# A change to a kernel

A Trainium2 kernel in raw Bass. Each change is traced through the code before it is run; then its result is given, and at the end why.

## The inputs

From the reference program:

~~~python
D_MODEL = 1024
BATCH = 1
SEQ = 512
DEPTH = 4
N_MIXERS = 4
EPS = 1e-6
CONV_WIDTH = 1024
CONV_K = 3
FOX_HEADS = 8
FOX_HEAD_DIM = 128
FOX_WIDTH = FOX_HEADS * FOX_HEAD_DIM
Q_BLOCK = 128
GDN_HEADS = 8
GDN_HEAD_DIM = 128
GDN_WIDTH = GDN_HEADS * GDN_HEAD_DIM
GDN_CONV_K = 4
GDN_CHUNK = 64
SWA_HEADS = 16
SWA_KV_HEADS = 4
SWA_GROUP = SWA_HEADS // SWA_KV_HEADS
SWA_HEAD_DIM = 64
SWA_WIDTH = SWA_HEADS * SWA_HEAD_DIM
SWA_KV_WIDTH = SWA_KV_HEADS * SWA_HEAD_DIM
WINDOW = 128
ROPE_THETA = 10000.0
N_CONV_LAYERS = (DEPTH + 3) // 4
N_FOX_LAYERS = (DEPTH + 2) // 4
N_GDN_LAYERS = (DEPTH + 1) // 4
N_SWA_LAYERS = DEPTH // 4
DEPTH_2 = 2
N_MIXERS_2 = 2
PLE_DIM = 256
D_FF = 4 * D_MODEL
HG_KDIM = 128
HG_HEADS = D_MODEL // HG_KDIM
HG_VDIM = D_MODEL // HG_HEADS
HG_QK = HG_HEADS * HG_KDIM
HG_V = HG_HEADS * HG_VDIM
HG_CHUNK = 64
N_HGRN = (DEPTH_2 + 1) // 2
MLA_HEADS = 16
MLA_Q_RANK = 384
MLA_KV_RANK = 256
MLA_NOPE = 128
MLA_ROPE = 64
MLA_V = 128
ROPE_BASE = 10000.0
def setup_inputs(seed=0):
    out = dict(first_inputs(seed))
    for name, value in second_inputs(seed + 1).items():
        if name != "x":
            out[name + "_2"] = value
    return out
def setup_inputs(seed=0):
    import zlib
    import numpy as np
    out = dict(_drawn_inputs(seed))
    spreads = {}
    factors = {'swa_sinks': 8.0, 'mla_q_norm_2': 5.824}
    for name, (base, spread) in spreads.items():
        noise = np.random.default_rng([zlib.crc32(name.encode()), seed]).standard_normal(out[name].shape)
        drawn = base * np.exp(spread * noise) if base else spread * noise
        out[name] = __import__('jax').numpy.asarray(drawn.astype(out[name].dtype))
    for name, factor in factors.items():
        out[name] = (out[name] * factor).astype(out[name].dtype)
    return out
~~~

## The kernel

This version passes the check below. Parts that the changes do not touch are left out, as marked.

~~~python
import math
from contextlib import ExitStack
import concourse.bass as bass
import numpy as np
from concourse import mybir
F32 = mybir.dt.float32
F32R = mybir.dt.float32r
I32 = mybir.dt.int32
ALU = mybir.AluOpType
ACT = mybir.ActivationFunctionType
AX = mybir.AxisListType
P = 128
S = 512
D = 1024
DT = D // P
EPS = 1e-6
NEG = -1.0e30
SLOTS = 4
AHEAD = SLOTS - 1
# ... lines 20 to 45 left out
    c["from"] = np.tile(np.where(k[:, None] >= k[None, :], 1.0, 0.0), (2, 1))
# ... lines 47 to 90 left out
FIRST_JOB = {}
N_JOBS = 0
for _name, _n in JOBS:
    FIRST_JOB[_name] = N_JOBS
# ... lines 95 to 109 left out
FIRST_SQUARE, STAT_NO, STAT_SIZE, _t = {}, {}, {}, 0
for _k, (_name, _n, _f) in enumerate(STATS):
    FIRST_SQUARE[_name], STAT_NO[_name], STAT_SIZE[_name] = _t, _k, (_n, _f)
    _t += _n
MSTEPS = [("hg", DT), ("mlp0", 4 * DT), ("ple0", DT), ("mla", 2 * DT), ("mlp1", 4 * DT), ("ple1", DT)]
M_DONE = {name: sum(n for _, n in MSTEPS[:k + 1]) for k, (name, _) in enumerate(MSTEPS)}
NTH_PLE = {name: k for k, name in enumerate(name for name, _ in MSTEPS if name.startswith("ple"))}
XSTEPS = ["load", "conv", "fox", "gdn", "swa", "final", "hg", "mlp0", "ple0", "mla", "mlp1", "ple1"]
X_DONE = {name: (k + 1) * DT for k, name in enumerate(XSTEPS)}
SUMMED = {"conv": "load", "fox": "conv_out", "gdn": "fox_out", "swa": "gdn_out", "hg": "swa_out", "final": "swa_squares",
          "hg_post": "hg_out", "mlp0": "hg_tiles", "mlp0_post": "mlp0_out", "ple0_post": "ple0_gate", "mla": "ple0_tiles",
          "mla_q": "mla_in", "mla_kv": "mla_in", "mla_post": "mla_outb", "mlp1": "mla_tiles", "mlp1_post": "mlp1_out",
          "ple1_post": "ple1_gate"}
SUMMED_BY = {phase: stage for stage, phase in SUMMED.items()}
# ... lines 124 to 134 left out
class Chain:
    def __init__(self, eng, sem):
        self.eng, self.sem, self.base, self.k = eng, sem, 0, 0
# ... lines 138 to 140 left out
    def wait(self):
        self.eng.wait_ge(self.sem, self.base + self.k)
    def enter(self, i, per):
        self.entry = self.base + self.k
        self.base, self.k, self.per = self.entry + i * per, 0, per
    def leave(self, trips):
        assert self.k == self.per, (self.k, self.per)
        self.base, self.k = self.entry + trips * self.per, 0
def at(buf, i, n=None):
    return buf[:, bass.ds(i, 1), :].rearrange("p a n -> p (a n)")
def hybrid_stack(nc, weights, x_t, p_t, consts, masks, params, positions, positions_2, sinks, out):
# ... lines 152 to 159 left out
    with ctx:
        def sb(name, shape, dt=F32):
            return ctx.enter_context(nc.sbuf_tensor(name, shape, dt))
# ... lines 163 to 167 left out
        def sem(name):
            if name not in sems:
                sems[name] = ctx.enter_context(nc.semaphore(name))
            return sems[name]
        K = Names()
        K.nc, K.sem, K.cols, K.out, K.weights, K.x_t, K.p_t, K.masks = nc, sem, cols, out, weights, x_t, p_t, masks
        K.consts_in, K.params_in, K.positions, K.positions_2, K.sinks_in = consts, params, positions, positions_2, sinks
        K.const, K.const_r = both("const", [P, n_const])
        K.param = sb("param", [P, n_params])
        K.sinks = sb("sink_rows", [P, 16])
        K.hg_cols = sb("hg_columns", [P, 2 * DT])
        K.raw = sb("weights_raw", [P, SLOTS, D])
        K.w_hi = sb("weights_high", [P, SLOTS, D], F32R)
        K.w_lo = sb("weights_low", [P, SLOTS, D], F32R)
        K.X = sb("residual", [P, DT, S])
        K.M = sb("mixed", [P, DT, S])
        K.act_hi = sb("activations_high", [P, 2 * DT, S], F32R)
        K.act_lo = sb("activations_low", [P, 2 * DT, S], F32R)
        K.ident_r = sb("ident_r", [P, P], F32R)
        K.mask_r = sb("mask_r", [P, 2 * P], F32R)
        K.sel_r = sb("select_rows", [P, 2, P], F32R)
        K.sq = sb("squares", [P, 2, S])
        K.rstd, K.rstd_r = both("rstd", [P, S])
        K.root, K.root_r = both("root", [P, S])
        K.y, K.y_r = both("to_split", [P, 2, S])
        K.work = sb("work", [P, WORK])
        K.ps = [ctx.enter_context(nc.psum_tensor(f"bank{k}", [P, S], F32)) for k in range(8)]
        K.job_sems = dict(raw=[sem(f"raw_full{k}") for k in range(SLOTS)], high=sem("weights_high_ready"),
                          low=sem("weights_low_ready"), done=sem("jobs_done"),
                          bank=[sem(f"bank_free{k}") for k in range(SLOTS)])
        def c(name, parts=P):
            a, w = const_cols[name]
            return K.const[0:parts, a:a + w]
        K.c = c
        K.col = lambda name, j: K.param[:, cols[name] + j:cols[name] + j + 1]
        for name in ("constants_in", "x_ready", "y_done", "split_high_done", "split_done",
                     "square_ready", "square_used", "rstd_ready", "vector_steps", "scalar_steps", "stored", "masks_ready", "position", "waits_ended"):
# ... lines 205 to 208 left out
        def _(sync):
# ... lines 210 to 222 left out
            sync.dma_start(K.M[:, 0, 0:2 * P], masks).then_inc(sem("masks_in"), 16)
# ... lines 224 to 264 left out
                dve.sem_inc(K.job_sems["bank"][k], 1)
# ... lines 266 to 268 left out
def weight_high(e, c, i=None):
    js, s, off = e.K.job_sems, c % SLOTS, 0 if i is None else i
    e.eng.wait_ge(js["raw"][s], off * 16 + 16 * (c // SLOTS + 1))
    if c >= SLOTS:
        e.eng.wait_ge(js["done"], off * SLOTS + c - SLOTS + 1)
    e.K.nc.scalar.activation(e.K.w_hi[:, s, :], e.K.raw[:, s, :], ACT.Copy).then_inc(js["high"], 1)
# ... lines 275 to 279 left out
def weight_low(e, c, i=None):
    K, s, off = e.K, c % SLOTS, 0 if i is None else i
    e.eng.wait_ge(K.job_sems["high"], off * SLOTS + c + 1)
    for part in (slice(0, D // 2), slice(D // 2, D)):
# ... lines 284 to 292 left out
def job_wait(e, c, i=None):
    off = 0 if i is None else i
    e.eng.wait_ge(e.K.job_sems["done"], off * SLOTS + c + 1)
def bank_of(e, c):
    return e.K.ps[c % SLOTS]
def release(e, c):
    e.eng.sem_inc(e.K.job_sems["bank"][c % SLOTS], 1)
def job_start(e, c, i=None, halves=2):
    off = 0 if i is None else i
    js = e.K.job_sems
    e.eng.wait_ge(js["low"], off * (2 * SLOTS) + 2 * (c + SLOTS) + halves)
    e.eng.wait_ge(js["bank"][c % SLOTS], off + c // SLOTS + 1)
# ... lines 305 to 307 left out
def product(e, c, dst, tiles, chunk0=0, start=True, stop=True):
    K, s = e.K, c % SLOTS
    for n, t in enumerate(tiles):
        k = chunk0 + n
        wh, wl = K.w_hi[:, s, k * P:(k + 1) * P], K.w_lo[:, s, k * P:(k + 1) * P]
        first, last = start and n == 0, stop and n == len(tiles) - 1
        K.nc.tensor.matmul(dst, wh, K.act_hi[:, t, :], start=first, stop=False)
        K.nc.tensor.matmul(dst, wh, K.act_lo[:, t, :], start=False, stop=False)
        ins = K.nc.tensor.matmul(dst, wl, K.act_hi[:, t, :], start=False, stop=last)
    return ins
# ... lines 318 to 322 left out
def split_wait(e, stage, n):
    e.eng.wait_ge(e.K.sem("split_done"), FIRST_SPLIT[stage] + n)
# ... lines 325 to 331 left out
STAT_BANK = 7
def stat_scalar(e, stage, source, ready):
    K, (n, feats) = e.K, STAT_SIZE[stage]
    for k in range(0 if stage in SUMMED else n):
        t = FIRST_SQUARE[stage] + k
        ready(k)
        if t >= 2:
            e.eng.wait_ge(K.sem("square_used"), t - 1)
        K.nc.scalar.activation(K.sq[:, t % 2, :], source[:, k, :], ACT.Square, scale=feats ** -0.5) \
            .then_inc(K.sem("square_ready"), 1)
    root_scalar(e, stage)
IDLE_BANK = 4
def keep_busy(e, n):
# ... lines 345 to 360 stand in the diff
        e.eng.wait_ge(K.sem("square_ready"), t + 1)
        K.nc.tensor.matmul(K.ps[STAT_BANK][:, :], K.c("ones")[:, 0:P], K.sq[:, t % 2, :],
                           start=k == 0, stop=k == n - 1).then_inc(K.sem("square_used"), 1)
    if n == DT:
        keep_busy(e, 4)
def inverse_root(e, out, tmp, src, bias=None):
    e.steps.step(e.K.nc.scalar.activation(tmp, src, ACT.Ln, bias=e.K.c("eps") if bias is None else bias))
    e.steps.wait()
    return e.K.nc.scalar.activation(out, tmp, ACT.Exp, scale=-0.5)
def root_scalar(e, stage, preload=True):
# ... lines 371 to 377 stand in the diff
    bias = K.c("eps_squared") if stage in ("hg", "mla_q", "mla_kv") else K.c("eps")
    out, tmp = K.rstd[:, :], K.root[:, :]
    if stage in MLA_SUMS:
        out, tmp = K.M[:, MLA_SUMS[stage], :], K.M[:, 5, :]
    if stage == "mla":
        tmp = K.M[:, 5, :]
    inverse_root(e, out, tmp, K.ps[STAT_BANK][:, :], bias).then_inc(K.sem("rstd_ready"), 1)
MLA_SUMS = {"mla_q": 6, "mla_kv": 7}
def square_of(e, stage, k, src):
    K, t = e.K, FIRST_SQUARE[stage] + k
    e.eng.wait_ge(K.sem("square_used"), t - 1)
    K.nc.scalar.activation(K.sq[:, t % 2, :], src, ACT.Square, scale=STAT_SIZE[stage][1] ** -0.5) \
        .then_inc(K.sem("square_ready"), 1)
def sum_square(e, stage, k):
    K, t, v = e.K, FIRST_SQUARE[stage] + k, e.K.nc.vector
    e.eng.wait_ge(K.sem("square_ready"), t + 1)
    e.eng.wait_ge(K.sem("square_used"), t)
    sq, total = K.sq[:, t % 2, :], K.M[:, MLA_SUMS[stage], :] if stage in MLA_SUMS else K.root[:, :]
    if k:
        ins = v.tensor_tensor(total, total, sq, ALU.add)
    elif stage in MLA_SUMS:
        ins = v.scalar_tensor_tensor(total, K.root[:, :], EPS, sq, ALU.mult, ALU.add)
    else:
        ins = v.tensor_copy(total, sq)
    ins.then_inc(K.sem("square_used"), 1)
# ... lines 403 to 405 left out
    K = e.K
# ... lines 407 to 421 left out
    _, name, first = RAW[stage]
# ... lines 423 to 427 left out
    K = e.K
# ... lines 429 to 431 left out
def raw_opening(e, stage, c, sum_at=1):
    K = e.K
    jobs = [job_parts(e, c + r, None, A_TILES, "opened") for r in range(RAW[stage][0])]
    for k in range(EARLY):
        split_wait(e, stage + "_raw", k + 1)
# ... lines 437 to 441 left out
    for parts in jobs:
        for k in range(EARLY, DT):
            split_wait(e, stage + "_raw", k + 1)
            next(parts)
def stat_sum(e, stage):
    K, (n, _) = e.K, STAT_SIZE[stage]
# ... lines 448 to 451 left out
    e.eng.wait_ge(K.sem("square_used"), FIRST_SQUARE[stage] + n)
    total = K.M[:, MLA_SUMS[stage], :] if stage in MLA_SUMS else K.root[:, :]
    K.nc.tensor.matmul(K.ps[STAT_BANK][:, :], K.c("ones")[:, 0:P], total, start=True, stop=True) \
        .then_inc(K.sem("sum_ready"), 1)
def raw_quad(e, c, split, stage=None, tiles=A_TILES):
    jobs = [job_parts(e, c + r, None, tiles) for r in range(4)]
    for k in range(EARLY):
        split_wait(e, split, k + 1)
        for parts in jobs:
            next(parts)
    for r, parts in enumerate(jobs):
        for k in range(EARLY, DT):
            split_wait(e, split, k + 1)
# ... lines 465 to 467 left out
def quad_by_halves(e, c, split, tiles):
    jobs = [job_parts(e, c + r, None, tiles) for r in range(4)]
    for half in (range(DT // 2), range(DT // 2, DT)):
        for parts in jobs:
            for k in half:
                split_wait(e, split, k + 1)
                next(parts)
def renorm_vector(e, stage, c, fix_at=4):
    K, v, order = e.K, e.K.nc.vector, list(RAW).index(stage)
    jobs, split = RAW[stage][0], stage + "_h"
    stat_vector(e, stage)
    for k in range(DT + 1):
# ... lines 480 to 482 left out
        elif k == fix_at:
            for r in range(jobs):
                e.eng.wait_ge(K.sem("opened"), OPENED[stage] + r + 1)
                bank = bank_of(e, c + r)[:, :]
# ... lines 487 to 502 left out
def out_pe(e, phase, split, tiles=B_TILES, skip=0):
    c0 = FIRST_JOB[phase]
# ... lines 505 to 511 left out
class Begun:
    def __init__(self, e, phase, split, n):
        c0 = FIRST_JOB[phase]
        self.e, self.c0, self.split, self.n = e, c0, split, n
        self.parts = [job_parts(e, c0 + r, None, B_TILES) for r in range(n)]
    def chunks(self):
        for parts in self.parts:
            for k in range(HELD):
                split_wait(self.e, self.split, k + 1)
                next(parts)
                yield
    def finish(self):
        split_wait(self.e, self.split, DT)
# ... lines 525 to 528 left out
def ahead_act(e, phase, done=0):
    c0 = FIRST_JOB[phase]
    if SUMMED_BY.get(phase) in RAW:
        for n in range(DT):
            if n >= done:
                weight_high(e, c0 + n + AHEAD)
# ... lines 535 to 545 stand in the diff
        e.eng.wait_ge(K.sem("m_ready"), n + M_DONE[stage[:-5]] - DT + 1)
        source = K.M
    else:
        step = "swa" if stage == "hg" else XSTEPS[XSTEPS.index(stage) - 1]
        e.eng.wait_ge(K.sem("x_ready"), n + X_DONE[step] - DT + 1)
        source = K.X
    e.eng.wait_ge(K.sem("square_used"), n + first - 1)
    K.nc.scalar.activation(K.sq[:, (first + r) % 2, :], at(source, n), ACT.Square, scale=D ** -0.5) \
        .then_inc(K.sem("square_ready"), 1)
def add_square(e, stage, i, r):
    K, n, first = e.K, i * SLOTS + r, FIRST_SQUARE[stage]
    e.eng.wait_ge(K.sem("square_ready"), n + first + 1)
    e.eng.wait_ge(K.sem("square_used"), n + first)
    K.nc.vector.tensor_tensor(K.root[:, :], K.root[:, :], K.sq[:, (first + r) % 2, :], ALU.add) \
        .then_inc(K.sem("square_used"), 1)
def out_residual_dve(e, phase):
    K, c0, v, stage = e.K, FIRST_JOB[phase], e.K.nc.vector, SUMMED_BY[phase]
    e.steps.step(v.memset(K.root[:, :], 0.0))
# ... lines 564 to 566 left out
    for n in range(DT):
        job_wait(e, c0 + n)
        e.steps.step(v.tensor_tensor(K.X[:, n, :], bank_of(e, c0 + n)[:, :], K.X[:, n, :], ALU.add))
        e.steps.wait()
        release(e, c0 + n)
        e.eng.sem_inc(K.sem("x_ready"), 1)
        if stage == "hg":
            sq = K.sq[:, (FIRST_SQUARE[stage] + n) % 2, :]
            e.eng.wait_ge(K.sem("square_ready"), FIRST_SQUARE[stage] + n + 1)
            e.steps.step(v.scalar_tensor_tensor(K.root[:, :], sq, K.hg_cols[:, DT + n:DT + n + 1], K.root[:, :],
                                                ALU.mult, ALU.add))
            e.eng.wait_ge(K.sem("square_used"), FIRST_SQUARE[stage] + n)
            v.tensor_tensor(hg_final(K).sum, hg_final(K).sum, sq, ALU.add).then_inc(K.sem("square_used"), 1)
        else:
            add_square(e, stage, 0, n)
# ... lines 582 to 584 left out
def conv_fix(e, c, r):
    K, b = e.K, conv_buffers(e.K)
    e.eng.wait_ge(K.sem("opened"), OPENED["conv"] + r + 1)
    e.steps.step(K.nc.vector.tensor_tensor(b.opened[r], bank_of(e, c + r)[:, :], K.rstd[:, :], ALU.mult))
    e.steps.wait()
    e.eng.sem_inc(K.job_sems["done"], 1)
    release(e, c + r)
def conv_opening(e, c):
    K, jobs = e.K, [job_parts(e, c + r, None, A_TILES, "opened") for r in range(4)]
    def run(r, tiles):
        for k in tiles:
            split_wait(e, "conv_raw", k + 1)
# ... lines 597 to 608 left out
    c0 = FIRST_JOB["conv"]
# ... lines 610 to 623 left out
def conv_act(e):
    K, b, c0 = e.K, conv_buffers(e.K), FIRST_JOB["conv"]
# ... lines 626 to 629 left out
    def square(*tiles):
        for k in tiles:
            t = FIRST_SQUARE["conv"] + k
            if t >= 2:
                e.eng.wait_ge(K.sem("square_used"), t - 1)
            K.nc.scalar.activation(K.sq[:, t % 2, :], K.X[:, k, :], ACT.Square, scale=D ** -0.5) \
                .then_inc(K.sem("square_ready"), 1)
# ... lines 637 to 655 left out
    job_wait(e, c0 + 3)
# ... lines 657 to 659 left out
    with e.eng.Fori(0, DT - 1) as n:
        i = n + 1
        for r in range(4):
            if r:
                weight_high(e, c0 + r + AHEAD, i)
            if r == 1:
                e.eng.wait_ge(K.sem("conv_u"), i + 1)
                job_wait(e, c0 + 1, i)
                K.nc.scalar.activation(b.c, bank_of(e, c0 + 1)[:, :], ACT.Copy).then_inc(K.sem("conv_c"), 1)
                e.eng.wait_ge(K.sem("conv_c"), i + 1)
                release(e, c0 + 1)
        job_wait(e, c0 + 3, i)
        K.nc.scalar.activation(b.z, bank_of(e, c0 + 3)[:, :], ACT.Silu).then_inc(K.sem("conv_z"), 1)
# ... lines 673 to 678 left out
def conv_dve(e):
    K, b, c0, v = e.K, conv_buffers(e.K), FIRST_JOB["conv"], e.K.nc.vector
# ... lines 681 to 706 left out
    v.tensor_copy(K.mask_r[:, :], K.M[:, 0, 0:2 * P]).then_inc(K.sem("masks_ready"), 1)
# ... lines 708 to 712 left out
    def channel(i, inner, outer, opened):
# ... lines 714 to 716 left out
        if not opened:
            job_wait(e, c0 + 2, i)
# ... lines 719 to 748 left out
    e.eng.wait_ge(e.K.job_sems["bank"][c % SLOTS], off + c // SLOTS + 2)
# ... lines 750 to 775 left out
    K, b, nc, c0 = e.K, fox_buffers(e.K), e.K.nc, FIRST_JOB["fox"]
# ... lines 777 to 826 left out
def fox_act(e):
    K, b, nc, c0, cf = e.K, fox_buffers(e.K), e.K.nc, FIRST_JOB["fox"], FIRST_JOB["fox_f"]
# ... lines 829 to 837 left out
    nc.scalar.activation(b.e[0:H8, :], b.e[0:H8, :], ACT.Ln, bias=K.c("ones")[0:H8, 0:1]).then_inc(K.sem("fox_ln"), 1)
# ... lines 839 to 841 left out
    def head(i, more, first=False):
        for r in range(3):
            job_wait(e, c0 + r, i)
            nc.scalar.activation((b.q, b.k, b.v)[r], bank_of(e, c0 + r)[:, :], ACT.Copy,
                                 scale=P ** -0.5 if r == 0 else 1.0).then_inc(K.job_sems["bank"][(c0 + r) % SLOTS], 1)
# ... lines 847 to 859 left out
        job_wait(e, c0 + 3, i)
        nc.scalar.activation(b.z, bank_of(e, c0 + 3)[:, :], ACT.Silu).then_inc(K.job_sems["bank"][(c0 + 3) % SLOTS], 1)
# ... lines 862 to 871 left out
def fox_dve(e):
    K, b, nc, c0, cf, st = e.K, fox_buffers(e.K), e.K.nc, FIRST_JOB["fox"], FIRST_JOB["fox_f"], e.steps
# ... lines 874 to 882 left out
    job_wait(e, cf)
# ... lines 884 to 895 left out
    st.step(v.tensor_tensor_scan(ncum, K.c("ones")[0:H8, :], x, 0.0, ALU.mult, ALU.add))
# ... lines 897 to 908 left out
    with e.eng.Fori(0, H8) as i:
# ... lines 910 to 938 left out
        v.tensor_tensor(K.y[:, 0, :], K.ps[OUT_BANK][:, :], b.z, ALU.mult).then_inc(K.sem("y_done"), 1)
# ... lines 940 to 943 left out
class Ring:
# ... lines 945 to 953 left out
    def bank(self, use):
        return self.e.K.ps[self.banks[self.find(use)[1]]]
# ... lines 956 to 958 left out
    def claim(self, use, i):
        _, b, k, per = self.find(use)
        self.e.eng.wait_ge(self.free[b], i * per + k + 1)
    def written(self, ins):
        ins.then_inc(self.ready, 1)
# ... lines 964 to 970 left out
def job_with_waits(e, c, i, tiles, split, skip=0):
    parts = job_parts(e, c, i, tiles)
    for k in range(len(tiles)):
        split_wait(e, split, k + 1 + skip)
        next(parts)
def opening(e, c, split, tiles=A_TILES):
    pair = [job_parts(e, c + r, None, tiles) for r in range(2)]
    for k in range(len(tiles)):
        split_wait(e, split, k + 1)
# ... lines 980 to 982 left out
    K, s, dst = e.K, c % SLOTS, bank_of(e, c)[:, :]
# ... lines 984 to 990 left out
        ins = K.nc.tensor.matmul(dst, wl, K.act_hi[:, t, :], start=False, stop=k == len(tiles) - 1)
# ... lines 992 to 1031 left out
def gdn_pe(e):
    K, b, nc, c0, mm = e.K, gdn_buffers(e.K), e.K.nc, FIRST_JOB["gdn"], e.K.nc.tensor.matmul
    ring = Ring(e, "gdn_aux", (4, 5, 6), GDN_USES)
    ident, ones = K.c("ident"), K.c("ones")[:, 0:P]
    raw_opening(e, "gdn", FIRST_JOB["gdn_ba"])
    keys, values = job_parts(e, c0 + 1), job_parts(e, c0 + 2)
    for k in range(DT):
        split_wait(e, "gdn_h", k + 1)
# ... lines 1040 to 1045 left out
        ins = nc.tensor.transpose(K.ps[4][:, c * CH:(c + 1) * CH], block(b.bg, c)[0:CH, :], ident[0:CH, 0:CH])
    ins.then_inc(K.sem("gdn_gates_t"), 1)
    take(values, DT)
    def norm_sum(part, j, c):
        e.eng.wait_ge(K.sem("gdn_square"), j * 2 + part + 1)
        mm(bank_of(e, c)[:, :], ones, b.t[:, part, :], start=True, stop=True).then_inc(K.sem("gdn_norm_sum"), 1)
    gate = job_parts(e, c0 + 3)
# ... lines 1053 to 1057 left out
        def bank(use):
            return ring.bank(use)
# ... lines 1060 to 1190 left out
def gdn_act(e):
    K, b, nc, c0, st = e.K, gdn_buffers(e.K), e.K.nc, FIRST_JOB["gdn"], e.steps
# ... lines 1193 to 1199 left out
    def fetch(r, i=None):
        j, c = (0, c0 + r) if i is None else (i + 1, c0 + 4 + r)
        job_wait(e, c, i)
        act(b.u[:, r, 3:515], bank_of(e, c)[:, :], ACT.Copy).then_inc(K.sem("gdn_fetched"), 1)
# ... lines 1204 to 1218 left out
                .then_inc(K.job_sems["bank"][(c + part) % SLOTS], 1)
# ... lines 1220 to 1230 left out
    job_wait(e, cb)
# ... lines 1232 to 1255 left out
    def head(i, first, more):
# ... lines 1257 to 1260 left out
        for l in range(1, 6):
            ring.wait(f"w{l}", i)
            ring.read(f"w{l}", act(b.w, by_chunk(ring.bank(f"w{l}")[:, 0:NG * CH]), ACT.Copy))
            if l == 1:
                weight_high(e, c0 + 3 + AHEAD, i)
                job_wait(e, c0 + 3, i)
                act(b.z, bank_of(e, c0 + 3)[:, :], ACT.Copy).then_inc(K.job_sems["bank"][(c0 + 3) % SLOTS], 1)
# ... lines 1268 to 1295 left out
        act(b.r, K.ps[7][:, :], ACT.Square, scale=P ** -0.5).then_inc(K.sem("gdn_o_square"), 1)
        act(b.o, K.ps[7][:, :], ACT.Copy, scale=K.col("gdn_norm_w", 0)).then_inc(K.sem("gdn_o_free"), 1)
# ... lines 1298 to 1311 left out
    K, b, nc, c0 = e.K, gdn_buffers(e.K), e.K.nc, FIRST_JOB["gdn"]
# ... lines 1313 to 1329 left out
def gdn_dve(e):
    K, b, nc, c0, st, v = e.K, gdn_buffers(e.K), e.K.nc, FIRST_JOB["gdn"], e.steps, e.K.nc.vector
# ... lines 1332 to 1382 left out
    first = convolutions(0, (0, 1))
    job_wait(e, cb)
# ... lines 1385 to 1404 left out
    v.tensor_copy(b.tok, by_chunk(K.ps[4][:, 0:NG * CH])).then_inc(K.sem("gdn_tok_in"), 1)
# ... lines 1406 to 1523 left out
    last, split = H8 - 1, FIRST_SPLIT["gdn_y"] + H8
# ... lines 1525 to 1538 left out
    K, v = e.K, e.K.nc.vector
# ... lines 1540 to 1563 left out
def rope_sines(e, cos, sin, n_before):
    e.eng.wait_ge(e.K.sem("angles"), n_before + 1)
    e.K.nc.scalar.activation(sin, sin, ACT.Sin).then_inc(e.K.sem("tables"), 1)
    e.K.nc.scalar.activation(cos, cos, ACT.Sin).then_inc(e.K.sem("tables"), 1)
# ... lines 1568 to 1586 left out
    first = P if q == 0 else 0
    return ring.bank(use(f"s{half}{q // 2}"))[:, (q % 2) * 256 + first:(q % 2) * 256 + 256]
def swa_pe(e):
    K, b, nc, mm = e.K, swa_buffers(e.K), e.K.nc, e.K.nc.tensor.matmul
    ring, kv, first_q = swa_rings(e)
    ident, c0, cq = K.c("ident"), FIRST_JOB["swa_kv"], FIRST_JOB["swa"]
# ... lines 1593 to 1676 left out
    K, b = e.K, swa_buffers(e.K)
# ... lines 1678 to 1682 left out
def swa_act(e):
    K, b, act = e.K, swa_buffers(e.K), e.K.nc.scalar.activation
    ring, kv, first_q = swa_rings(e)
    renorm_scalar(e, "swa", FIRST_JOB["swa_kv"])
    c0, cq = FIRST_JOB["swa_kv"], FIRST_JOB["swa"]
    def evacuate(c, dst, func=ACT.Copy, scale=1.0):
        job_wait(e, c)
        act(dst, bank_of(e, c)[:, :], func, scale=scale).then_inc(K.job_sems["bank"][c % SLOTS], 1)
# ... lines 1691 to 1719 left out
    K, b = e.K, swa_buffers(e.K)
# ... lines 1721 to 1725 left out
    K, b, nc, st, v = e.K, swa_buffers(e.K), e.K.nc, e.steps, e.K.nc.vector
    ring, kv, first_q = swa_rings(e)
    c0, cq = FIRST_JOB["swa_kv"], FIRST_JOB["swa"]
# ... lines 1729 to 1791 left out
        first = t + FIRST_SPLIT["swa_y"]
# ... lines 1793 to 1798 left out
def hg_final(K):
    b = Names()
    b.sum, b.tmp, b.rstd = K.M[:, 7, :], K.M[:, 6, :], hg_buffers(K).r1
    return b
FINAL_BANK = 6
def final_pe(e):
    K = e.K
    K.nc.tensor.matmul(K.ps[FINAL_BANK][:, :], K.c("ones")[:, 0:P], hg_final(K).sum, start=True, stop=True) \
        .then_inc(K.sem("sum_ready"), 1)
def final_act(e):
    K, b = e.K, hg_final(e.K)
    e.eng.wait_ge(K.sem("sum_ready"), list(SUMMED).index("final") + 1)
    inverse_root(e, b.rstd, b.tmp, K.ps[FINAL_BANK][:, :]).then_inc(K.sem("rstd_ready"), 1)
def final_dve(e, k):
    K = e.K
# ... lines 1814 to 1816 left out
def out_m_dve(e, phase, step, add=False, before_end=DT):
    K, c0 = e.K, FIRST_JOB[phase]
    count, base = K.sem("m_ready"), M_DONE[step] - before_end
    if phase in SUMMED_BY:
        e.steps.step(K.nc.vector.memset(K.root[:, :], 0.0))
        e.steps.wait()
    if phase == "hg_out":
        for n in range(DT):
            job_wait(e, c0 + n)
# ... lines 1826 to 1834 stand in the diff
            job_wait(e, c0 + r, i)
            m = at(K.M, i * SLOTS + r)
            src = bank_of(e, c0 + r)[:, :]
            ins = K.nc.vector.tensor_tensor(m, src, m, ALU.add) if add else K.nc.vector.tensor_copy(m, src)
# ... lines 1839 to 1846 stand in the diff
        e.eng.wait_ge(K.sem("x_ready"), X_DONE[step] - DT + k + 1)
        K.nc.scalar.activation(K.act_hi[:, tile0 + k, :], K.X[:, k, :], ACT.Copy, scale=col(k) if col else 1.0) \
            .then_inc(K.sem("split_high_done"), 1)
        if squares:
            square_of(e, squares, k, K.X[:, k, :])
        yield
def post_dve(e, step, weight, col0, split=None, tile0=0, col=None, squares=None):
    K, v = e.K, e.K.nc.vector
# ... lines 1855 to 1861 left out
    stat_vector(e, step + "_post")
    for k in range(DT):
        e.steps.step(v.scalar_tensor_tensor(K.M[:, k, :], K.M[:, k, :], K.col(weight, col0 + k), K.rstd[:, :],
# ... lines 1865 to 1868 left out
        v.tensor_tensor(K.X[:, k, :], K.X[:, k, :], K.M[:, k, :], ALU.add).then_inc(K.sem("x_ready"), 1)
        if squares and k:
            sum_square(e, squares, k - 1)
    if split:
        low(DT - 1)
    if squares:
        sum_square(e, squares, DT - 1)
# ... lines 1876 to 1878 left out
def hg_buffers(K):
# ... lines 1880 to 1884 left out
    b.q, b.v, b.ki = K.root[:, :], K.rstd[:, :], K.sq
# ... lines 1886 to 1888 left out
def hg_pe(e):
    K, b, nc, c0, mm = e.K, hg_buffers(e.K), e.K.nc, FIRST_JOB["hg"], e.K.nc.tensor.matmul
# ... lines 1891 to 1898 left out
    def head(i, jobs):
# ... lines 1900 to 1902 left out
        ring.claim("vt", i)
# ... lines 1904 to 1906 left out
        ring.written(ins)
        e.eng.wait_ge(K.sem("hg_decayed"), i * 2 + 2)
        e.eng.wait_ge(K.sem("hg_k_end"), i * 2 + 2)
        ring.claim("at0", i)
        settle(e)
        for n in range(NG):
            first, second = 2 * n, 2 * n + 1
            dst = block(ring.bank("at0"), n)
            mm(dst[TOP, TOP], chunk(b.ki[:, 0, :], first), chunk(b.fd[:, 0, :], first), start=True, stop=True)
            mm(dst[BOTTOM, BOTTOM], chunk(b.ki[:, 0, :], second), chunk(b.fd[:, 0, :], second), start=True, stop=True)
            mm(dst[TOP, BOTTOM], chunk(b.k[:, 0, :], first), chunk(b.fd[:, 0, :], second), start=True, stop=True)
            ins = mm(dst[BOTTOM, TOP], chunk(b.k[:, 1, :], second), chunk(b.fd[:, 1, :], first), start=True, stop=True)
        ring.written(ins)
        ring.claim("at1", i)
# ... lines 1921 to 1925 left out
        ring.written(ins)
        take(fill, 6)
        e.eng.wait_ge(K.sem("hg_k_scaled"), i + 1)
        for d in range(2):
            ring.claim(f"ke{d}", i)
# ... lines 1931 to 1933 left out
            ring.written(ins)
            take(fill, 2)
        for d in range(2):
            ke = (b.ke0, b.ke1)[d]
            ring.wait_read(f"ke{d}", i)
            ring.claim(f"ks{d}", i)
# ... lines 1940 to 1964 left out
    c0 = FIRST_JOB["hg_gate"]
# ... lines 1966 to 1968 left out
    stat_tensor(e, "hg_post")
def hg_act(e):
    K, b, nc, c0, act, st = e.K, hg_buffers(e.K), e.K.nc, FIRST_JOB["hg"], e.K.nc.scalar.activation, e.steps
# ... lines 1972 to 1978 left out
    def gates(i=None):
# ... lines 1980 to 1982 left out
        for d in range(2):
            job_wait(e, c + d, i)
            act(b.f[:, d, :], bank_of(e, c + d)[:, :], ACT.Sigmoid).then_inc(K.job_sems["bank"][(c + d) % SLOTS], 1)
# ... lines 1986 to 2004 left out
    def evacuate(r, dst, scale, i=None):
        c = c0 + r if i is None else c0 + 4 + r
        job_wait(e, c, i)
        act(dst, bank_of(e, c)[:, :], ACT.Copy, scale=scale).then_inc(K.job_sems["bank"][c % SLOTS], 1)
    def head(i, more, jobs):
# ... lines 2010 to 2032 left out
        act(b.r, K.ps[7][:, :], ACT.Square, scale=P ** -0.5).then_inc(K.sem("hg_o_square"), 1)
# ... lines 2034 to 2045 left out
    def gate_silu(t):
        c, split = FIRST_JOB["hg_gate"] + t, FIRST_SPLIT["hg_y"]
        job_wait(e, c)
        e.eng.wait_ge(K.sem("y_done"), t + split)
        act(b.q, bank_of(e, c)[:, :], ACT.Silu).then_inc(K.job_sems["bank"][c % SLOTS], 1)
# ... lines 2051 to 2066 left out
    c0 = FIRST_JOB["hg_gate"]
    for t in range(2, DT):
        if t >= 6:
            weight_high(e, c0 + t + AHEAD)
        gate_silu(t)
        y_pair_scalar(e, "hg_y", t)
# ... lines 2073 to 2079 stand in the diff
    ring = Ring(e, "hg_aux", (4, 5, 6), HG_USES)
    def step(ins):
        st.step(ins)
        st.wait()
    rows = K.param[:, K.cols["hg_lb_logits_2"]:K.cols["hg_lb_logits_2"] + 3 * DT].rearrange("p (a t) -> p a t", a=3)
# ... lines 2085 to 2097 left out
    def gated(t):
        evacuated(e, FIRST_JOB["hg_gate"] + t)
        e.eng.wait_ge(K.sem("split_done"), t + FIRST_SPLIT["hg_y"])
        v.tensor_tensor(K.y[:, 0, :], K.M[:, t, :], b.q, ALU.mult).then_inc(K.sem("y_done"), 1)
# ... lines 2102 to 2211 left out
def mlp_pe(e, name):
    c0 = FIRST_JOB[name]
    raw_quad(e, c0, name + "_h", name)
    def second(q):
# ... lines 2216 to 2231 left out
def mlp_act(e, name, layer):
    K, relu, c0, y0 = e.K, mlp_buffers(e.K), FIRST_JOB[name], FIRST_SPLIT[name + "_y"]
    relus = 4 * DT * (XSTEPS[:XSTEPS.index(name)].count("mlp0"))
    root_scalar(e, name, False)
    def first(q, n, r, trip, weight=True):
        if weight:
            weight_high(e, c0 + r + AHEAD, trip)
        e.eng.wait_ge(K.sem("relu_done"), q * DT + n + relus + 1)
        e.eng.wait_ge(K.sem("split_done"), q * DT + n + y0)
        K.nc.scalar.activation(K.y[:, 0, :], relu, ACT.Square).then_inc(K.sem("y_done"), 1)
        e.eng.wait_ge(K.sem("y_done"), q * DT + n + y0 + 1)
        K.nc.scalar.activation(at(K.act_hi, n + DT), K.y[:, 0, :], ACT.Copy).then_inc(K.sem("split_high_done"), 1)
# ... lines 2244 to 2258 left out
    for n in range(DT):
# ... lines 2260 to 2264 left out
        e.eng.wait_ge(K.sem("m_ready"), M_DONE[name] - DT + n + 1)
        square_of(e, name + "_post", n, K.M[:, n, :])
def mlp_dve(e, name, layer):
    K, relu, c0, v, y0 = e.K, mlp_buffers(e.K), FIRST_JOB[name], e.K.nc.vector, FIRST_SPLIT[name + "_y"]
    relus = 4 * DT * (XSTEPS[:XSTEPS.index(name)].count("mlp0"))
# ... lines 2270 to 2274 left out
    def first(q, n, r, trip):
        relu_n = q * DT + n + relus + 1
        job_wait(e, c0 + r, trip)
        v.scalar_tensor_tensor(relu, bank_of(e, c0 + r)[:, :], 0.0, K.rstd[:, :], ALU.max, ALU.mult) \
            .then_inc(K.sem("relu_done"), 1)
        e.eng.wait_ge(K.sem("relu_done"), relu_n)
        release(e, c0 + r)
        e.eng.wait_ge(K.sem("split_high_done"), q * DT + n + y0 + 1)
        v.tensor_tensor(at(K.act_lo, n + DT), K.y[:, 0, :], at(K.act_hi, n + DT).bitcast(F32),
                        ALU.subtract).then_inc(K.sem("split_done"), 1)
    def second(q, n, r, trip, copy=False):
        m_before = q * DT + n + M_DONE[name] - 4 * DT
        if r == 0:
            e.eng.wait_ge(K.sem("m_ready"), m_before)
        job_wait(e, c0 + DT + r, trip)
        m, src = at(K.M, n), bank_of(e, c0 + r)[:, :]
        ins = v.tensor_copy(m, src) if copy else v.tensor_tensor(m, src, m, ALU.add)
        ins.then_inc(K.sem("m_ready"), 1)
        e.eng.wait_ge(K.sem("m_ready"), m_before + 1)
        release(e, c0 + DT + r)
# ... lines 2295 to 2299 left out
    with e.eng.Fori(0, TRIP) as i:
        for r in range(SLOTS):
            second(0, i * SLOTS + r, r, i, True)
    with e.eng.Fori(0, 2) as k:
        quarter(k + 1)
        with e.eng.Fori(0, TRIP) as i:
            for r in range(SLOTS):
                second(k + 1, i * SLOTS + r, r, k * 2 * TRIP + i + 2 * TRIP)
    quarter(3)
    for n in range(DT):
        second(3, n, n % SLOTS, 6 * TRIP + n // SLOTS)
# ... lines 2311 to 2313 left out
        sum_square(e, name + "_post", n)
    post_dve(e, name, "post_mlp_norm_2", layer * DT, f"ple{layer}_h", DT)
PLE_USES = [f"e{t}" for t in range(DT)]
# ... lines 2317 to 2320 left out
def ple_pe(e, name):
    ring, nth, layer = Ring(e, "ple_aux", (4, 5, 6), PLE_USES), NTH_PLE[name], name[-1]
    c0, gate = FIRST_JOB[name + "_proj"], FIRST_JOB[name + "_gate"]
    split_wait(e, name + "_p", 2)
    def projected(k):
        e.eng.wait_ge(ring.ready, nth * DT + 4 * k + 4)
        e.eng.sem_inc(e.K.job_sems["done"], 1)
        release(e, c0 + k)
    for k in range(2):
        job_start(e, c0 + k)
        for t in range(4):
            use = PLE_USES[4 * k + t]
            ring.claim(use, nth)
            ring.written(product(e, c0 + k, ring.bank(use)[:, :], A_TILES[:2], 2 * t))
            if (k, t) == (0, 1):
                stat_sum(e, f"mlp{layer}_post")
# ... lines 2337 to 2339 left out
    quad_by_halves(e, gate, name + "_h", B_TILES)
    for r in range(4, DT):
        job(e, gate + r, None, B_TILES)
    ring.wait_read("e6", nth)
    stat_tensor(e, name + "_post")
def ple_act(e, name, layer):
    K, act, nth = e.K, e.K.nc.scalar.activation, NTH_PLE[name]
    ring = Ring(e, "ple_aux", (4, 5, 6), PLE_USES)
    gate = FIRST_JOB[name + "_gate"]
    def projected(t):
        use = PLE_USES[t]
        ring.wait(use, nth)
        ring.read(use, act(ple_projected(K, t), ring.bank(use)[:, :], ACT.Copy))
    weight_high(e, gate + 1)
    projected(0)
    root_scalar(e, f"mlp{layer}_post", False)
    projected(1)
    h = post_act(e, f"mlp{layer}", name + "_h", DT)
    for k in range(DT):
# ... lines 2359 to 2371 stand in the diff
            weight_high(e, gate + n + 4)
# ... lines 2373 to 2383 stand in the diff
    K, v, nth = e.K, e.K.nc.vector, NTH_PLE[name]
    ring = Ring(e, "ple_aux", (4, 5, 6), PLE_USES)
    gate = FIRST_JOB[name + "_gate"]
    e.eng.sem_inc(K.sem("y_done"), DT + 2)
    if not nth:
        cos, sin, ints, ang, turns = mla_angles(K)
        take(rope_angles(e, "mla_freq", cos, sin, ROPES_BEFORE, ints.bitcast(I32), ang, turns), 8)
    for n in range(DT):
# ... lines 2392 to 2400 stand in the diff
        post_dve(e, name, "ple_norm_2", layer * DT, "mla_h", 0, lambda k: K.col("pre_mix_norm_2", DT + k), "mla")
ROPE_ROT = ["key"] + [f"rot{k}{s}" for k in range(4) for s in range(2)]
def mla_angles(K):
    return [K.work[:, k * S:(k + 1) * S] for k in (12, 13, 16, 17, 18)]
def mla_rope_rings(e):
    return Ring(e, "mla_rope", (4,), ["second"]), Ring(e, "mla_rot", (5, 6), ROPE_ROT)
# ... lines 2407 to 2412 left out
def mla_buffers(K):
# ... lines 2414 to 2423 left out
    b.p = [[p[:, 0, :], p[:, 1, :]], [K.sq[:, 0, :], K.sq[:, 1, :]]]
# ... lines 2425 to 2431 left out
def mla_pe(e):
    K, b, nc, mm, c0 = e.K, mla_buffers(e.K), e.K.nc, e.K.nc.tensor.matmul, FIRST_JOB["mla_in"]
    ident = K.c("ident")
    second, rot = mla_rope_rings(e)
    ring = Ring(e, "mla_aux", (4, 5, 6, 7), mla_uses())
    raw_quad(e, c0, "mla_h", "mla")
# ... lines 2438 to 2444 stand in the diff
        product(e, cr + k, bank_of(e, cr + k)[:, :], [8, 9, 10])
    def second_of(k):
        second.claim("second", k)
        second.written(product(e, cr + k, second.bank("second")[:, :], [8, 9, 10], 3))
    def done(k):
        e.eng.wait_ge(second.ready, k + 1)
        e.eng.sem_inc(K.job_sems["done"], 1)
    def rotate(use, src):
        rot.claim(use, 0)
        rot.written(mm(rot.bank(use)[:, :], K.c("rotate"), src, start=True, stop=True))
    def turn(k):
        evacuated(e, cr + k)
# ... lines 2457 to 2464 stand in the diff
    for k in range(1, 4):
        first(k)
        done(k - 1)
        turn(k - 1)
        second_of(k)
    done(3)
    turn(3)
    split_wait(e, "mla_ckv", 2)
    for part, out in ((0, "mla_outa"), (1, "mla_outb")):
        c0 = FIRST_JOB[("mla_a", "mla_b")[part]]
# ... lines 2475 to 2479 left out
    stat_tensor(e, "mla_post")
def mla_pair_pe(e, b, ring, ident, trip, c, i, s):
    K, nc, mm = e.K, e.K.nc, e.K.nc.tensor.matmul
    job_start(e, c, i)
    product(e, c, bank_of(e, c)[:, :], [8, 9, 10])
    ring.claim(f"n1_{s}", trip)
    ring.written(product(e, c, ring.bank(f"n1_{s}")[:, :], [8, 9, 10], 3))
    ring.wait(f"n1_{s}", trip)
    e.eng.sem_inc(K.job_sems["done"], 1)
    job_start(e, c + 1, i)
    for use, chunk0 in (("k0", 0), ("k1", 2), ("v1", 6)):
        ring.claim(f"{use}_{s}", trip)
        ring.written(product(e, c + 1, ring.bank(f"{use}_{s}")[:, :], [11, 12], chunk0))
    product(e, c + 1, bank_of(e, c + 1)[:, :], [11, 12], 4).then_inc(K.job_sems["done"], 1)
# ... lines 2494 to 2496 left out
    for what in MLA_ORDER[4:]:
        use, h, q = f"{what}_{s}", int(what.strip("stov")[0]), int(what[-1])
        ring.claim(use, trip)
# ... lines 2500 to 2531 left out
        ring.written(ins)
def mla_act(e):
    K, b, act, c0 = e.K, mla_buffers(e.K), e.K.nc.scalar.activation, FIRST_JOB["mla_in"]
    second, rot = mla_rope_rings(e)
    ring = Ring(e, "mla_aux", (4, 5, 6, 7), mla_uses())
    scale = (128 + 64) ** -0.5
    def take_out(r):
        bank = K.job_sems["bank"][(c0 + r) % SLOTS]
        act(K.M[:, r, :], bank_of(e, c0 + r)[:, :], ACT.Copy).then_inc(bank, 1)
    for r in range(4):
        job_wait(e, c0 + r)
        weight_high(e, c0 + r + 4)
        take_out(r)
        if r < 3:
            evacuated(e, c0 + r)
            square_of(e, "mla_q", r, K.M[:, r, :])
    root_scalar(e, "mla", False)
    job_wait(e, c0 + 4)
# ... lines 2550 to 2552 left out
    norm_split_scalar(e, "mla_cq", 3, DT)
    for k in range(2):
        evacuated(e, c0 + 3 + k)
        square_of(e, "mla_kv", k, K.M[:, 3 + k, :])
    c0 = FIRST_JOB["mla_rope"]
    weight_high(e, c0 + AHEAD)
    for k in range(4):
        second.wait("second", k)
        act(mla_turned(b, 2 * k), bank_of(e, c0 + k)[:, :], ACT.Copy, scale=scale).then_inc(K.job_sems["bank"][(c0 + k) % SLOTS], 1)
        second.read("second", act(mla_turned(b, 2 * k + 1), second.bank("second")[:, :], ACT.Copy, scale=scale))
# ... lines 2563 to 2569 left out
    for part, out in ((0, "mla_outa"), (1, "mla_outb")):
        c0 = FIRST_JOB[("mla_a", "mla_b")[part]]
        with e.eng.Fori(0, 2) as i:
            for s in range(2):
                trip, c, per = i + 2 * part, c0 + 2 * s, len(mla_uses())
                weight_high(e, c + AHEAD, i)
                job_wait(e, c, i)
                act(b.qn_hi[:, 0, :], bank_of(e, c)[:, :], ACT.Copy, scale=scale).then_inc(K.sem("mla_high"), 1)
# ... lines 2578 to 2590 left out
                job_wait(e, c + 1, i)
                act(b.v[:, 0, :], bank_of(e, c + 1)[:, :], ACT.Copy).then_inc(K.job_sems["bank"][(c + 1) % SLOTS], 1)
# ... lines 2593 to 2605 left out
                                           ring.bank(use)[:, :].rearrange("p (a d) -> p a d", d=P), ACT.Copy))
                    else:
                        ring.wait(use, trip)
                        act(at(K.act_hi, i * 4 + 2 * s + h), ring.bank(use)[:, :], ACT.Copy) \
                            .then_inc(K.sem("split_high_done"), 1)
        if part:
# ... lines 2612 to 2618 stand in the diff
    second, rot = mla_rope_rings(e)
    ring = Ring(e, "mla_aux", (4, 5, 6, 7), mla_uses())
    scale = (128 + 64) ** -0.5
    def step(ins):
        st.step(ins)
        st.wait()
    e.eng.sem_inc(K.sem("y_done"), DT)
    for r in (second, rot):
        r.begin()
    for k in range(3):
        sum_square(e, "mla_q", k)
    e.eng.wait_ge(K.sem("tables"), 2 * ROPES_BEFORE + 2)
    stat_vector(e, "mla_q")
    norm_split_vector(e, "mla_cq", K.M, "mla_q_norm_2", 0, 3, DT, K.M[:, MLA_SUMS["mla_q"], :])
    for k in range(2):
        sum_square(e, "mla_kv", k)
    job_wait(e, c0 + 5)
    v.tensor_tensor(b.k_raw, bank_of(e, c0 + 5)[:, :], K.rstd[:, :], ALU.mult).then_inc(K.job_sems["bank"][(c0 + 5) % SLOTS], 1)
# ... lines 2637 to 2643 left out
    norm_split_vector(e, "mla_ckv", K.M[:, 3:5, :], "mla_kv_norm_2", 0, 2, DT + 3, K.M[:, MLA_SUMS["mla_kv"], :])
    for k in range(4):
        if k == 3:
            second.wait_read("second", 3)
# ... lines 2648 to 2662 left out
    for part, out in ((0, "mla_outa"), (1, "mla_outb")):
        c0 = FIRST_JOB[("mla_a", "mla_b")[part]]
        with e.eng.Fori(0, 2) as i:
            st.enter(i, 2 * MLA_STEPS)
            for s in range(2):
# ... lines 2668 to 2670 left out
                v.scalar_tensor_tensor(b.qn_lo[:, 0, :], bank_of(e, c)[:, :], scale, b.qn_hi[:, 0, :].bitcast(F32),
                                       ALU.mult, ALU.subtract).then_inc(K.job_sems["bank"][c % SLOTS], 1)
# ... lines 2673 to 2712 left out
ROPES_BEFORE = int("swa" in XSTEPS)
# ... lines 2714 to 2731 left out
def tiles_of(w, first, n=DT):
# ... lines 2733 to 2829 left out
~~~

## The check

Each version is built for the chip and then run in the instruction-level simulator with its race detector on. The run must end, and the outputs must be finite and agree with the reference within bounds. A version can fail by a data race, a semaphore race, a deadlock, NaN or inf, wrong values, a read of memory that it has not written, or a refusal by the build. The simulator fills memory that was never written with NaN and refuses most reads of bytes that still belong to an earlier tile.

## Change 1, to the kernel above

~~~diff
--- before.py
+++ after.py
@@ -345,16 +345,23 @@
     K = e.K
     for _ in range(n):
         K.nc.tensor.matmul(K.ps[IDLE_BANK][:, :], K.c("ident"), K.c("ones"), start=True, stop=True)
+LATE_SQUARES = 2
+SUMMED_LATE = ("hg_post", "ple0_post", "mla_post", "ple1_post")
 def stat_tensor(e, stage):
     K, (n, _) = e.K, STAT_SIZE[stage]
     if STAT_NO[stage]:
         e.eng.wait_ge(K.sem("rstd_ready"), STAT_NO[stage])
     if stage in SUMMED:
-        keep_busy(e, 3)
-        e.eng.wait_ge(K.sem("square_used"), FIRST_SQUARE[stage] + n)
-        K.nc.tensor.matmul(K.ps[STAT_BANK][:, :], K.c("ones")[:, 0:P], K.root[:, :], start=True, stop=True) \
+        first = FIRST_SQUARE[stage]
+        e.eng.wait_ge(K.sem("square_used"), first + n - LATE_SQUARES)
+        K.nc.tensor.matmul(K.ps[STAT_BANK][:, :], K.c("ones")[:, 0:P], K.root[:, :], start=True, stop=False) \
             .then_inc(K.sem("sum_ready"), 1)
-        keep_busy(e, 5)
+        keep_busy(e, 1)
+        for t in range(first + n - LATE_SQUARES, first + n):
+            e.eng.wait_ge(K.sem("square_ready"), t + 1)
+            K.nc.tensor.matmul(K.ps[STAT_BANK][:, :], K.c("ones")[:, 0:P], K.sq[:, t % 2, :], start=False,
+                               stop=t == first + n - 1).then_inc(K.sem("square_used"), 1)
+        keep_busy(e, 4)
         return
     for k in range(n):
         t = FIRST_SQUARE[stage] + k
@@ -371,7 +378,7 @@
     K, (n, _) = e.K, STAT_SIZE[stage]
     if preload:
         K.nc.scalar.preload_act_table_set("natural_log_exp_and_others")
-    if stage in SUMMED:
+    if stage in SUMMED and stage not in SUMMED_LATE:
         e.eng.wait_ge(K.sem("sum_ready"), list(SUMMED).index(stage) + 1)
     else:
         e.eng.wait_ge(K.sem("square_used"), FIRST_SQUARE[stage] + n)
@@ -535,11 +542,16 @@
             square_tile(e, SUMMED_BY[phase], 0, n)
             raw_high(e, SUMMED_BY[phase], n)
         return
+    if phase in SUMMED_BY:
+        for n in range(DT):
+            weight_high(e, c0 + n + AHEAD)
+            if n == DT - 1:
+                weight_high(e, c0 + DT + AHEAD)
+            square_tile(e, SUMMED_BY[phase], 0, n)
+        return
     with e.eng.Fori(0, DT // SLOTS) as i:
         for r in range(SLOTS):
             weight_high(e, c0 + r + AHEAD, i)
-            if phase in SUMMED_BY:
-                square_tile(e, SUMMED_BY[phase], i, r)
 def square_tile(e, stage, i, r):
     K, n, first = e.K, i * SLOTS + r, FIRST_SQUARE[stage]
     if stage.endswith("_post"):
@@ -1826,9 +1838,20 @@
             K.nc.vector.tensor_copy(K.M[:, n, :], bank_of(e, c0 + n)[:, :]).then_inc(count, 1)
             e.eng.wait_ge(count, base + n + 1)
             release(e, c0 + n)
-            add_square(e, SUMMED_BY[phase], 0, n)
+            if n < DT - LATE_SQUARES:
+                add_square(e, SUMMED_BY[phase], 0, n)
             final_dve(e, n)
         e.eng.wait_ge(K.sem("x_ready"), X_DONE["final"])
+        return
+    if phase in SUMMED_BY:
+        for n in range(DT):
+            job_wait(e, c0 + n)
+            m = K.M[:, n, :]
+            K.nc.vector.tensor_tensor(m, bank_of(e, c0 + n)[:, :], m, ALU.add).then_inc(count, 1)
+            e.eng.wait_ge(count, base + n + 1)
+            release(e, c0 + n)
+            if n < DT - LATE_SQUARES:
+                add_square(e, SUMMED_BY[phase], 0, n)
         return
     with e.eng.Fori(0, DT // SLOTS) as i:
         for r in range(SLOTS):
@@ -1839,8 +1862,6 @@
             ins.then_inc(count, 1)
             e.eng.wait_ge(count, i * SLOTS + r + base + 1)
             release(e, c0 + r)
-            if phase in SUMMED_BY:
-                add_square(e, SUMMED_BY[phase], i, r)
 def post_act(e, step, split, tile0=0, col=None, squares=None):
     K = e.K
     for k in range(DT):
@@ -2073,7 +2094,6 @@
     nc.scalar.preload_act_table_set("natural_log_exp_and_others")
     ahead_act(e, "hg_out")
     root_scalar(e, "hg_post", False)
-    weight_high(e, FIRST_JOB["mlp0"] + AHEAD)
     take(post_act(e, "hg", "mlp0_h", 0, mlp_col(K, 0), "mlp0"), DT)
 def hg_dve(e):
     K, b, nc, c0, st, v = e.K, hg_buffers(e.K), e.K.nc, FIRST_JOB["hg"], e.steps, e.K.nc.vector
@@ -2359,13 +2379,11 @@
         if k < DT - 2:
             projected(k + 2)
         take(h, 1)
-        if k in (2, 5):
-            weight_high(e, gate + 2 + k // 5)
+        if k in (3, 4):
+            weight_high(e, gate + k - 1)
     def square(n):
         e.eng.wait_ge(K.sem("m_ready"), M_DONE[name] - DT + n + 1)
         square_of(e, name + "_post", n, K.M[:, n, :])
-    if not nth:
-        rope_sines(e, *mla_angles(K)[:2], ROPES_BEFORE)
     for n in range(DT):
         job_wait(e, gate + n)
         if n < DT - 1 and gate + n + 4 < N_JOBS:
@@ -2373,11 +2391,12 @@
         act(K.M[:, n, :], bank_of(e, gate + n)[:, :], ACT.Sigmoid).then_inc(K.job_sems["bank"][(gate + n) % SLOTS], 1)
         if n:
             square(n - 1)
-    square(DT - 1)
+        if n == SLOTS - 1 and not nth:
+            rope_sines(e, *mla_angles(K)[:2], ROPES_BEFORE)
+    if gate + DT + AHEAD < N_JOBS:
+        weight_high(e, gate + DT + AHEAD)
     K.nc.scalar.preload_act_table_set("natural_log_exp_and_others")
     root_scalar(e, name + "_post", False)
-    if gate + DT + AHEAD < N_JOBS:
-        weight_high(e, gate + DT + AHEAD)
     if not nth:
         take(post_act(e, name, "mla_h", 0, lambda k: K.col("pre_mix_norm_2", DT + k), "mla"), DT)
 def ple_dve(e, name, layer):
@@ -2392,9 +2411,14 @@
         evacuated(e, gate + n)
         ring.wait_read(PLE_USES[n], nth)
         v.tensor_tensor(K.M[:, n, :], ple_projected(K, n), K.M[:, n, :], ALU.mult).then_inc(K.sem("m_ready"), 1)
-        if n:
+        if 0 < n <= DT - LATE_SQUARES:
             sum_square(e, name + "_post", n - 1)
-    sum_square(e, name + "_post", DT - 1)
+    last = FIRST_SQUARE[name + "_post"] + DT - 1
+    e.eng.wait_ge(K.sem("m_ready"), M_DONE[name])
+    e.eng.wait_ge(K.sem("square_used"), last - 1)
+    e.eng.wait_ge(K.sem("square_ready"), last)
+    v.scalar_tensor_tensor(K.sq[:, last % 2, :], K.M[:, DT - 1, :], 1.0 / D, K.M[:, DT - 1, :], ALU.mult, ALU.mult) \
+        .then_inc(K.sem("square_ready"), 1)
     if nth:
         post_dve(e, name, "ple_norm_2", layer * DT)
     else:
@@ -2438,7 +2462,6 @@
     job(e, c0 + 4)
     stat_sum(e, "mla_q")
     job(e, c0 + 5)
-    split_wait(e, "mla_cq", 3)
     cr = FIRST_JOB["mla_rope"]
     def first(k):
         job_start(e, cr + k)
@@ -2457,8 +2480,13 @@
         second.wait_read("second", k)
         for s in range(2):
             rotate(f"rot{k}{s}", mla_turned(b, 2 * k + s))
-    first(0)
-    second_of(0)
+    job_start(e, cr)
+    second.claim("second", 0)
+    for k in range(3):
+        split_wait(e, "mla_cq", k + 1)
+        product(e, cr, bank_of(e, cr)[:, :], [8 + k], k, k == 0, k == 2)
+        ins = product(e, cr, second.bank("second")[:, :], [8 + k], 3 + k, k == 0, k == 2)
+    second.written(ins)
     evacuated(e, c0 + 5)
     rotate("key", b.k_raw)
     stat_sum(e, "mla_kv")
@@ -2612,7 +2640,6 @@
             K.nc.scalar.preload_act_table_set("natural_log_exp_and_others")
         ahead_act(e, out)
     root_scalar(e, "mla_post", False)
-    weight_high(e, FIRST_JOB["mlp1"] + AHEAD)
     take(post_act(e, "mla", "mlp1_h", 0, mlp_col(K, 1), "mlp1"), DT)
 def mla_dve(e):
     K, b, v, st, c0 = e.K, mla_buffers(e.K), e.K.nc.vector, e.steps, FIRST_JOB["mla_in"]
~~~

### Trace

1. Hunks in order.
   - `stat_tensor`: the root matmul opens a group in bank 7. The last two squares join it from `K.sq`, and PE increments `square_used` for them.
   - `root_scalar`: four stages wait `square_used` instead of `sum_ready`.
   - `ahead_act`: summed phases are unrolled, and weight c0+11 is folded in.
   - `out_m_dve`: unrolled, with `add_square` only for n < 6.
   - `hg_act`, `mla_act`: the separate `weight_high` is removed.
   - `ple_act`: gate weights, `rope_sines` and the final weight move, and `square(DT - 1)` goes.
   - `ple_dve`: DVE sums k = 0..5 and writes square 7 itself.
   - `mla_pe`: the first rope job is interleaved per tile over two banks.

2. Counting for hg_post and mla_post, with f = first.
   - DVE adds squares 0..5, so `square_used` reaches f+6. PE waits f+8-2 = f+6, so `root` holds six squares.
   - PE then waits `square_ready` f+7 and f+8, multiplies slots (f+6)%2 and (f+7)%2, and raises `square_used` to f+7 and f+8.
   - Scalar's square 7 waits `n + first - 1` = f+6, so square 5 is out of its slot. Square 6 waits f+5. Neither waits on a PE increment, so there is no cycle.
   - Every square is counted once.

3. Could the two increment sources of `square_used` be confused? PE starts only after f+6, which is DVE's last increment of the stage. The next stage's DVE increment follows `wait_ge(K.sem("square_used"), t)` with t at least f+8. The sources alternate in a forced order.

4. Accumulation group in bank 7.
   - Flags are start True/stop False, then False/False, then False/True at t = f+7. `keep_busy(e, 1)` falls between but writes bank 4, so its start cannot clear bank 7's bits; the Trainium skill's PSUM page limits that clearing to the bank written.
   - The previous reader of bank 7 is closed by the `rstd_ready` wait.
   - Operands are SBUF fp32 squares with the same `ones`, as in the unsummed branch.

5. Does scalar read bank 7 or overwrite `root` too soon? `root_scalar` waits f+8, carried by the last matmul of the group. The TensorE page says matmuls complete in program order, so the root read is finished too. `Ln` may then write `K.root`. `sum_ready` still gets one increment per stage, so later waits at `list(SUMMED).index(stage) + 1` keep their numbers. The late stages need no `sum_ready` wait.

6. `ahead_act` unrolled.
   - n = 0 prepares c0+3, n = 4 prepares c0+7, n = 7 prepares c0+10 and then c0+11. Removed was `FIRST_JOB["mlp0"] + AHEAD`, equal to c0+11 if mlp0 follows directly. The `JOBS` list is left out, but c0+10 followed by that job has to be consecutive in the old code for the slots to rotate, which agrees.
   - c0+11 waits `done` at c0+8, so job c0+7 must end before scalar issues square 7. Job c0+7 needs its high weights (n = 4) and the bank of c0+3.
   - DVE releases that bank at n = 3, before `add_square` 3. Reaching n = 3 needs squares 0..2, all issued earlier on scalar. No loop closes.

7. `out_m_dve` unrolled: the hg branch now returns explicitly. The mla branch always adds, while the old one depended on `add`; phase mla_outb follows mla_outa into the same M, so addition fits, though its call is left out. Job waits c0+n+1 equal the old i*4+c0+r+1. The count base M_DONE-8 gives waits base+1..base+8. Bank (c0+n)%4 is unchanged.

8. ple tail.
   - DVE loop n = 1..6 sums k = 0..5. Scalar squares n = 1..7 give indices 0..6. With last = f+7, DVE waits `square_used` f+6 (slot's former square 5 consumed), `square_ready` f+7 (square 6 written) and m_ready `M_DONE[name]` (its own M[:,7] landed).
   - The write goes to slot (f+7)%2, while square 6 sits in the other. Its increment makes f+8, after scalar's f+7.
   - The value is M*(1/1024)*M, equal to the activation's square scaled by D**-0.5, given feats = D. `STATS` is left out, but these tiles are D wide.
   - Both inputs are the same SBUF tile, so the VectorE quadrant hazard does not arise.

9. Is anything written to `sq` before PE finishes? Scalar's next square belongs to stage "mla" and comes after `root_scalar`, which needs f+8. DVE's next `root` write is in `post_dve` after `stat_vector`. PE's reads precede both.

10. ple weights.
    - gate+2 at k = 3 waits `done` for the first projection job. gate+3 at k = 4 waits for the second, which needs all eight ring writes.
    - e6 needs e3 read and e7 needs e4 read. Scalar has issued `projected(0..6)` by k = 4, so both hold before `projected(7)`. PE's done needs `ring.ready`, not e7's read. PE lines between are left out in part.
    - gate+11 waits for gate+7, whose bank was released by the sigmoid of gate+3. PE computes gate+7 before `stat_tensor`.

11. `rope_sines` after n = 3: DVE issues `take(rope_angles(...), 8)` before its loop, so `angles` needs nothing from scalar's sigmoids. mla_dve waits `tables` before `stat_vector(e, "mla_q")`, so the later time is still covered. The projected tiles already coexisted with the angle tiles.

12. `mla_pe` first rope job.
    - Old `first(0)` read chunks 0..2 into its bank, `second_of(0)` chunks 3..5 into bank 4. New calls use chunks k and 3+k, tile 8+k, start at k = 0, stop at k = 2, for each bank. The groups are open at once but in different banks.
    - `split_wait` k+1 precedes each tile's read, and the third covers all later products.
    - `job_start` needs the high weights of c0+6, issued at r = 2, and bank (c0+2)%4, freed by `take_out(2)`; neither depends on mla_cq. `second.claim` depends on DVE's `begin`, issued before the splits.
    - `second.written(ins)` hangs on the very last matmul, so `done(0)` implies both banks finished.

13. Forecast. The riskiest new access is DVE's write into `K.sq[:, last % 2, :]`, closed by `e.eng.wait_ge(K.sem("square_used"), last - 1)` and by `square_ready` at `last`. The riskiest wait is weight c0+11 ahead of square 7, closed by DVE releasing c0+3's bank before that point. No printed line gives a fault; the remaining doubt is in left-out job tables and helper lines. A pass is expected.

Verdict before the run: it passes the check (chance of passing: 85 in 100).

### Result

The version passed the check. It also gave the right result on a Trainium2 chip.

## Why change 1 passed

A near version failed with a semaphore race:

~~~text
SemaphoreRace: DVE (I-14895) increments semaphore 116:square_ready from 71 to 72 and is not ordered after PE (I-8988)'s wait for it >= 71, which can be met by Activation (I-2105) (incremented it to 71) and also by this update: on hardware the wait may pass after either.
~~~

From that version to this one:

~~~diff
--- before.py
+++ after.py
@@ -2417,4 +2417,5 @@
     e.eng.wait_ge(K.sem("m_ready"), M_DONE[name])
     e.eng.wait_ge(K.sem("square_used"), last - 1)
+    e.eng.wait_ge(K.sem("square_ready"), last)
     v.scalar_tensor_tensor(K.sq[:, last % 2, :], K.M[:, DT - 1, :], 1.0 / D, K.M[:, DT - 1, :], ALU.mult, ALU.mult) \
         .then_inc(K.sem("square_ready"), 1)
~~~

The change splits one count between two engines. In the ple stages, Activation (`ple_act`) makes squares 0 to 6 and DVE (`ple_dve`) writes square 7 itself, each raising `square_ready`; `stat_tensor` then makes PE wait for `t + 1` per late square.

The message's 71 and 72 give `first` = 64 and `last` = 71. PE waits for 71 before reading slot 70 % 2 = 0 and for 72 before slot 1.

Without the added line, DVE holds `square_used` >= 70, its own six sums, and `m_ready`. Neither shows that Activation's square 6 has landed: that square waits for its own tile's `m_ready` and for `square_used` >= 69, and nothing that DVE waits for comes after it. DVE's increment could therefore be the one that meets PE's wait for 71, with slot 0 still holding an older square. The message names exactly this: PE's wait can be met by Activation or by DVE.

`e.eng.wait_ge(K.sem("square_ready"), last)` makes DVE increment only after Activation's 71st, so 71 means square 6 and 72 means square 7. An increment that a `>=` wait does not count but could also be met by must be ordered after that wait or after the increments that the wait counts; here it is the latter. `square_used` >= 70 separately frees slot 1, since square 5 has been consumed. A stale read on a chip by the near version is possible by the message's wording; no chip run of it is shown.

The trace in hindsight. Step 8 decided it: it put DVE's wait for `square_ready` f+7 before its increment to f+8, the line the near version lacks, and step 13 named it again.

Step 7 has a false phrase, "the hg branch now returns explicitly": the old code also returned right after `e.eng.wait_ge(K.sem("x_ready"), X_DONE["final"])`; the diff merely reuses that `return` as the end of the new branch.

Step 4's "The previous reader of bank 7 is closed by the `rstd_ready` wait" is false for two of the four stages. That wait covers only the previous statistic's reader; before hg_post `hg_act` still reads `K.ps[7]` for each head's output, and before mla_post the ring `mla_aux` uses bank 7. In the printed lines Activation issues its reads before the stage's squares, and PE's wait for `square_used` at f+6 follows squares 0 to 5, so that wait covers them too.

Left-out lines carried step 6 (mlp0 following directly), step 7 (the call for mla_outb), step 8 (feats = D), step 10 (PE lines between) and step 11 (whether eight takes reach the `angles` increment, and the tiles' place in `work`). The pass settles these for the simulated run; the correct chip result agrees.

To carry over. When a change moves one producer of a counted semaphore to another engine, check that the new producer waits for the previous count, or for something that follows the wait on that count, before its increment, as well as for its slot to be free.
